# A change to a kernel

A Trainium2 kernel in raw Bass. Each change is traced through the code before it is run; then its result is given, and at the end why.

## The inputs

From the reference program:

~~~python
D_MODEL = 1024
BATCH = 1
SEQ = 256
DEPTH = 1
GRID_W = 64
CTX_LEN = 256
D_CONV = D_MODEL // 2
CONV_K = 3
D_SSM = D_MODEL // 2
SSM_GROUP = 16
N_GROUPS = D_SSM // SSM_GROUP
STATE = 64
N_DIR = 2
D_FF = -(-8 * D_MODEL // (3 * 256)) * 256
D_IN_PROJ = 3 * D_CONV + D_SSM + 2 * D_MODEL
SPLITS = [D_CONV, 2 * D_CONV, 3 * D_CONV, 3 * D_CONV + D_SSM, 3 * D_CONV + D_SSM + D_MODEL]
U_LO, U_HI = 3 * D_CONV, 3 * D_CONV + D_SSM
RMS_EPS = 1e-6
DT_MIN, DT_MAX = 1e-3, 1e-1
kernel_name = "hybrid_shortconv_s5_adaln_prefix_block"
~~~

The reference program's inputs, by name, type and shape:

~~~text
x: float32 [1, 256, 1024]
c: float32 [1, 1024]
ctx: float32 [1, 256, 1024]
c_ctx: float32 [1024]
w_mod: float32 [1, 1024, 6144]
b_mod: float32 [1, 6144]
norm1_g: float32 [1, 1024]
norm2_g: float32 [1, 1024]
w_in: float32 [1, 1024, 4096]
b_in: float32 [1, 4096]
conv_w: float32 [1, 3, 512]
w_out_a: float32 [1, 512, 1024]
lam_re: float32 [1, 2, 32, 64]
lam_im: float32 [1, 2, 32, 64]
log_dt: float32 [1, 2, 32]
b_re: float32 [1, 2, 32, 64, 16]
b_im: float32 [1, 2, 32, 64, 16]
c_re: float32 [1, 2, 32, 16, 64]
c_im: float32 [1, 2, 32, 16, 64]
d_skip: float32 [1, 512]
w_glu: float32 [1, 512, 2048]
b_glu: float32 [1, 2048]
w_o: float32 [1, 1024, 1024]
w_ff_in: float32 [1, 1024, 5632]
w_ff_out: float32 [1, 2816, 1024]
final_g: float32 [1024]
~~~

## The kernel

This version passes the check below. Parts that the changes do not touch are left out, as marked.

~~~python
from contextlib import ExitStack
import concourse.bass as bass
from concourse import mybir
ACT = mybir.ActivationFunctionType
ALU = mybir.AluOpType
F32 = mybir.dt.float32
F32R = mybir.dt.float32r
P = 128
D = 1024
KD = D // P
NT = 256
DC = D // 2
KC = DC // P
DFF = 2816
KF = DFF // P
GRID_W = 64
H = 16
NG = DC // H
NS = 64
DG = 2 * NG
CH = 8
NC = NT // CH
EPS = 1e-6
PI = 3.141592653589793
TWO_PI_HI, TWO_PI_MID = 6.28125, 0.0019350051879882812
TWO_PI_LO = 2 * PI - TWO_PI_HI - TWO_PI_MID
PI_BELOW = 3.1415925
ROUND = 1.5 * 2.0 ** 23
V_BMOD, V_BIN, V_BGLU, V_N1, V_N2, V_FG, V_CONV = 0, 48, 76, 92, 100, 108, 116
C_GB, C_GC, C_XIN, C_U, C_GA, C_GATEB = 0, DC, 2 * DC, 3 * DC, 4 * DC, 4 * DC + D
N_RAW = 3
UNIT = 2048
HALF = UNIT // 2
N_PIECE = 4
def build(nc, t, out, ctx):
    base = -(-nc.sbuf_base // 64) * 64
    def at(name, kb, shape, dt=F32):
        return nc.alloc_sbuf_tensor_at(name, shape, dt, offset=base + int(kb * 1024))
# ... lines 39 to 57 left out
    X = at("X", 104, [P, DG, 2 * NC])
# ... lines 59 to 65 left out
    toep = at("toep", 136, [P, NG, CH * H])
    acc_g2 = at("acc_g2", 140, [P, D])
    h2_hi = at("h2_hi", 136, [P, KD, NT], F32R)
    h2_lo = at("h2_lo", 144, [P, KD, NT], F32R)
    piece = at("piece", 152, [P, N_PIECE, D])
    par_b = at("par_b", 168, [P, 2, DG, H])
    par_c = at("par_c", 176, [P, 2, DG, H])
    h_hi = at("h_hi", 152, [P, KD, NT], F32R)
    h_lo = at("h_lo", 160, [P, KD, NT], F32R)
    ya = at("ya", 168, [P, KD, NT])
    sgb = at("sgb", 176, [P, KD, NT])
    a_hi = at("a_hi", 168, [P, 4, NT], F32R)
    a_lo = at("a_lo", 172, [P, 4, NT], F32R)
    silu_g = at("silu_g", 176, [P, 2, NT])
    gu = at("gu", 178, [P, 2, NT])
    e_re = at("e_re", 184, [P, 9, DG])
    e_im = at("e_im", 186.25, [P, 9, DG])
    tc = at("tc", 188.5, [P, 2, DG, CH])
    s_hi = at("s_hi", 184, [P, KC, NT], F32R)
    s_lo = at("s_lo", 188, [P, KC, NT], F32R)
    fin = at("fin", 184, [P, 2, D])
    sm = at("sm", 192.5, [P, 16, DG])
    tA = at("tA", 197, [P, 512])
    tB = at("tB", 199, [P, 512])
    s32 = at("s32", 197, [P, KC, NT])
    zrow = at("zrow", 180, [1, P + 512])
    mrg = at("mrg", 192.5, [P, 2, NT])
    yb = at("yb", 194.5, [P, 2, NT])
    sq = at("sq", 201, [P, 4, NT])
    bc = at("bc", 199, [P, 2, NT])
    gv = at("gv", 201, [P, 2, NT])
    cv = at("cv", 203, [P, 2, NT])
    y_rows = at("y_rows", 201, [P, CH, 8, H])
    sg = at("sg", 201, [P, 2, NT])
    end = [205.0]
    def small(name, cols, rows=P):
        end[0] += -(-cols // 8) * 8 / 256
        return at(name, end[0] - -(-cols // 8) * 8 / 256, [rows, cols])
    ident, ones, vecT = small("ident", P), small("ones", P), small("vecT", P)
    csil, bu, d_skip = small("csil", 16), small("bu", NG), small("d_skip", NG, H)
    sgn, halfpi, epsc = small("sgn", 1), small("halfpi", 1), small("epsc", 1)
    ssum, srow, rstd = small("ssum", 4), small("srow", 4), small("rstd", 4)
    mod1, gs1, mod2, gs2 = small("mod1", 32), small("gs1", 16), small("mod2", 32), small("gs2", 8)
    d_diag = at("d_diag", 196.5, [H, 8, H])
    assert end[0] <= 207.7, end[0]
    bank = [ctx.enter_context(nc.psum_tensor(f"bank{i}", [P, 512], F32)) for i in range(8)]
    r_dram = nc.dram_tensor("r_scratch", (NG, H, 240), F32, kind="Internal").ap()
    def sem(name):
        return ctx.enter_context(nc.semaphore(name))
    rows_in_s, lam_s, par_c_s, par_b_s, x_s, ctx_s, pack_s, xtok2_s, out_s, toep_s = (sem(n) for n in (
        "rows_loaded", "lam_loaded", "par_c_loaded", "par_b_loaded", "x_loaded", "ctx_loaded", "packs_loaded",
        "xtok2_loaded", "out_stored", "toep_loaded"))
    r_out_s = [sem(f"r_rows_stored{i}") for i in range(2)]
    raw_full = [sem(f"raw_full{i}") for i in range(N_RAW)]
    piece_full = [sem(f"piece_full{i}") for i in range(N_PIECE)]
    piece2_full = [sem(f"piece2_full{i}") for i in range(N_PIECE)]
    S = {n: sem(n) for n in (
        "mod_rows_ready mod1_T zeroed consts dt_ready lamdt_ready mag_ready trig_arg sin_done dve_step powers_ready "
        "rows_T csil_ready vec_ready sums_done sqrt_done rstd_ready x_scaled h_hi_ready h_lo_ready xn_mm xn_evac gs_ready h_ready "
        "piece_used_pe piece_used_dve acc_ready mod2_mm mod2_ready g2_mm g2_ready "
        "cpow_ready h_mm h_evac r_added u_mm u_rows u_T u_packed b_ready b_Tmm b_Tevac x_mm x_evac back_done rev_ready scan_done "
        "raw_used mm_done evac_act evac_dve ya_scaled y_mm y_evac s_T s_gelu s_hi_done s_ready "
        "hi_done lo_done sg_ready mrg_ready mul_done m_hi_done m_ready xT_mm xT_evac "
        "sq_ready ss_mm sqrt2_done t2_ready h2_hi_done h2_ready zrow_ready "
        "gate_mm up_mm silu_done prod_done a_hi_done act_ready fo_used x2_mm x2_ready sqf_ready xg_ready ssf_mm "
        "fin_T sqrt3_done rstd3_done fin_act fin_dve").split()}
    w_in, w_oa, w_glu, w_o, w_fi, w_fo = (t[n] for n in ("w_in", "w_out_a", "w_glu", "w_o", "w_ff_in", "w_ff_out"))
    def rows_of(w, col, n):
        return w[:, col:col + n].rearrange("(k p) n -> p k n", p=P)
    units = [(KD, [(0, 256, rows_of(w_in, C_U + 256 * q, 256))]) for q in range(2)]
    for q in range(2):
        units += [(KD, [(0, 256, rows_of(w_in, c + 256 * q, 256))]) for c in (C_GC, C_XIN, C_GB)]
    units += [(KC, [(0, 512, rows_of(w_oa, 512 * q, 512))]) for q in range(2)]
    units += [(KD, [(0, 256, rows_of(w_in, C_GA + 256 * q, 256))]) for q in range(8)]
    n_native = len(units) - 4
    units += [(KC, [(256 * j, 256, rows_of(w_glu, c + 256 * q, 256)) for j, c in enumerate((D, 0))]) for q in range(4)]
    units += [(KD, [(0, 256, rows_of(w_o, 256 * q, 256))]) for q in range(4)]
    n_pre = len(units)
    n_turn = KF // 2
    U0_GC, U0_OA, U0_GATE, U0_GLU, U0_WO = 2, 8, 10, 18, 22
    F_SPLIT = 2 * (n_native - U0_GATE)
    G0 = 2 * KD - F_SPLIT
    split0 = 2 * (n_pre - n_native)
    split1 = split0 + 4
    ffn_slot = [(n_pre + j) % N_RAW for j in range(3)]
# ... lines 151 to 156 left out
    def kview(ap, k):
        return ap.rearrange("p (k n) -> p k n", k=k)
    def half_of(buf, slot, half, k):
        n = UNIT // k // 2
        return kview(buf[slot][:, :], k)[:, :, half * n:half * n + n]
    conv_tiles = ["act", "act", "dve", "dve", "dve", "dve"] * 2
    evac_by = conv_tiles + ["act"] * 8 + ["act"] * 16 + ["act", "act", "dve", "dve"] * 4 + ["dve"] * 8
    T_OA, T_GATE, T_GLU, T_WO = 12, 20, 36, 52
    Y_AT, S_AT = 8, 10
    def evac_count(tile):
        by = evac_by[tile]
        return S["evac_" + by], evac_by[:tile + 1].count(by)
    def bias_of(col):
        c = V_BIN + (col // P if col < C_U else col // P - KC)
        return vecT[:, c:c + 1]
    def half_used(n):
        if n < G0:
            return T_GATE + F_SPLIT + n + 1
        n -= G0
        return T_GLU + 2 * n + 2 if n < 8 else T_WO + n - 8 + 1
    def h_banks(c):
        return (4, 7) if c % 2 else (5, 6)
    def mod_rest(m):
        return (m // 3, m % 3) if m < 24 else (m - 24, 3)
    def cut_of(n):
        q = n_native + n // 2
        return units[q][0] if q < n_pre else (KD, KD, 2)[q - n_pre]
    def unit_used(q):
        if q < U0_GC:
            return S["u_mm"], q + 1
        if q < U0_OA:
            return S["mm_done"], 2 * (q - U0_GC) + 2
        if q < U0_GATE:
            return S["mm_done"], T_OA + 4 * (q - U0_OA) + 4
        return S["mm_done"], T_GATE + 2 * (q - U0_GATE) + 2
# ... lines 192 to 197 left out
        def load_unit(q):
            slot, (k, parts) = q % N_RAW, units[q]
            old = q - N_RAW
            if old >= 0 and old < n_native:
                sp.wait_ge(*unit_used(old))
            elif old >= 0:
                sp.wait_ge(S["lo_done"], 2 * (old - n_native) + 2)
            for c0, n, src in parts:
                sp.dma_start(kview(raw[:, slot, :], k)[:, :, c0:c0 + n], src).then_inc(raw_full[slot], 16)
# ... lines 207 to 232 left out
        def load_ffn(j, turn, slot):
            if j < 2:
                src = w_fi[:, bass.ds(turn * 256 + j * DFF, 256)].rearrange("(k p) n -> p k n", p=P)
                sp.dma_start(kview(raw[:, slot, :], KD), src).then_inc(raw_full[slot], 16)
            else:
                src = w_fo[bass.ds(turn * 256, 256), :].rearrange("(k p) n -> p k n", p=P)
                sp.dma_start(kview(raw[:, slot, :], 2), src).then_inc(raw_full[slot], 16)
# ... lines 240 to 251 left out
        for tt in range(2):
# ... lines 253 to 257 left out
    def _(pool):
# ... lines 259 to 261 left out
        g.affine_select(out=ident[:, :], in_=ident[:, :], compare_op=ALU.not_equal, fill=1.0, base=0,
                        pattern=[[-1, P]], channel_multiplier=1).then_inc(S["consts"], 1)
        for i, (buf, rows, value) in enumerate(((ones, slice(0, P), 1.0), (halfpi, slice(0, P), PI / 2),
                                 (epsc, slice(0, P), EPS), (sgn, slice(0, NS), 1.0), (sgn, slice(NS, P), -1.0))):
            pool.wait_ge(S["consts"], i + 1)
            g.memset(buf[rows, :], value).then_inc(S["consts"], 1)
        def mod_piece(m):
            n, (k, c) = 16 + m, mod_rest(m)
            if m < N_PIECE:
                pool.wait_ge(S["piece_used_pe"], n - N_PIECE + 1)
            elif 24 <= m < 24 + N_PIECE:
                pool.wait_ge(S["mm_done"], T_GLU)
            else:
                pool.wait_ge(S["piece_used_dve"], m - N_PIECE + 1)
            pool.dma_start(piece[:, n % N_PIECE, :], t["w_mod"][k * P:(k + 1) * P, (2 + c) * D:(3 + c) * D]
                           ).then_inc(piece2_full[n % N_PIECE], 16)
        for m in range(24):
            mod_piece(m)
        for f in range(KD):
            pool.wait_ge(S["evac_act"], evac_count(T_GATE + f)[1])
            g.tensor_tensor(ya[:, f, :], ya[:, f, :], gv[:, f % 2, :], ALU.mult).then_inc(S["ya_scaled"], 1)
        pool.wait_ge(S["evac_act"], evac_count(T_GATE + 15)[1])
        pool.wait_ge(S["ya_scaled"], KD)
        pool.wait_ge(S["scan_done"], 1)
        for m in range(24, 28):
            mod_piece(m)
        for f in range(KD):
            pool.wait_ge(*evac_count(T_GLU + 4 * (f // 2) + 2 + f % 2))
            if f >= 2:
                pool.wait_ge(S["m_ready"], f - 1)
            if f == 4 or f == 6:
                mod_piece(26 + f // 2)
            g.tensor_tensor(mrg[:, f % 2, :], yb[:, f % 2, :], sgb[:, f, :], ALU.mult).then_inc(S["mul_done"], 1)
            pool.wait_ge(S["mul_done"], f + 1)
            g.tensor_tensor(mrg[:, f % 2, :], mrg[:, f % 2, :], ya[:, f, :], ALU.add).then_inc(S["mrg_ready"], 1)
        mod_piece(30)
        mod_piece(31)
        pool.wait_ge(S["mrg_ready"], KD)
        g.memset(zrow[:, :], 0.0).then_inc(S["zrow_ready"], 1)
    n_const = 6
    LR, LI, LD, DT, MAG, SN, CS, DEN, NR, FR, FI, T0, T1, T2, T3, T4, T5, T6 = range(18)
    AR = [LR, LI, LD, DT, MAG]
    QI = [SN, CS, DEN, NR, FR]
    @block.scalar
    def _(act):
        A, copy = nc.scalar.activation, nc.scalar.copy
        act.wait_ge(lam_s, 16)
        A(sm[:, DT, :], sm[:, LD, :], ACT.Exp).then_inc(S["dt_ready"], 1)
        act.wait_ge(S["rows_T"], 2)
        A(csil[:, :], bank[7][:, P:P + 16], ACT.Silu).then_inc(S["csil_ready"], 1)
        copy(vecT[:, :], bank[7][:, 0:P]).then_inc(S["vec_ready"], 1)
        act.wait_ge(S["lamdt_ready"], 1)
        A(sm[:, MAG, :], sm[:, T0, :], ACT.Exp).then_inc(S["mag_ready"], 1)
        act.wait_ge(S["consts"], n_const)
        act.wait_ge(S["trig_arg"], 1)
        A(sm[:, SN, :], sm[:, T1, :], ACT.Sin).then_inc(S["sin_done"], 1)
        A(sm[:, CS, :], sm[:, T2, :], ACT.Sin, bias=halfpi[:, 0:1], scale=-1.0).then_inc(S["sin_done"], 1)
        act.wait_ge(x_s, 16)
        for tt in range(4):
            if tt == 2:
# ... lines 322 to 328 left out
        for tt in range(4):
            A(xtok[:, tt, :], xtok[:, tt, :], ACT.Copy, scale=rstd[:, tt:tt + 1]).then_inc(S["x_scaled"], 1)
        for k in range(KD):
            act.wait_ge(S["xn_mm"], k + 1)
            copy(xnT[:, k, :], bank[k % 4][:, :]).then_inc(S["xn_evac"], 1)
        def h_rows(c):
            act.wait_ge(S["h_mm"], c + 1)
            if c % 2 == 0 and c >= 4:
                act.wait_ge(r_out_s[c // 2 % 2], 16)
            for b in range(2):
                src = bank[h_banks(c)[b]][0:H, :].rearrange("h (g n) -> h g n", g=4)
                dst = r_rows[:, c // 2 % 2, 4 * b:4 * b + 4, :]
                if c % 2 == 0:
                    copy(dst[:, :, 128:256], src).then_inc(S["h_evac"], 1)
                else:
                    copy(dst[:, :, 16:128], src[:, :, 0:112])
                    copy(dst[:, :, 0:16], src[:, :, 112:128]).then_inc(S["h_evac"], 1)
            if c % 2:
                act.wait_ge(S["r_added"], c // 2 + 1)
# ... lines 348 to 350 left out
        for b in range(2):
            copy(mod_rows[:, 512 * b:512 * (b + 1)], bank[4 + b][0:2, :]).then_inc(S["mod_rows_ready"], 1)
        act.wait_ge(S["gs_ready"], 1)
        act.wait_ge(S["xn_evac"], KD)
# ... lines 355 to 369 left out
        def b_T_evac(n):
            act.wait_ge(S["b_Tmm"], n + 1)
            if n >= 4:
                act.wait_ge(S["x_mm"], n - 3)
            copy(b_T[:, n % 4, :], bank[5 + n % 2][:, :]).then_inc(S["b_Tevac"], 1)
        def x_evac(n):
            act.wait_ge(S["x_mm"], n + 1)
            copy(X[:, 4 * n:4 * n + 4, :], bank[(4, 7)[n % 2]][:, 0:256].rearrange("p (g c) -> p g c", g=4)
                 ).then_inc(S["x_evac"], 1)
        def ssm_pair(i):
            if i < 8:
                b_T_evac(2 * i)
                b_T_evac(2 * i + 1)
            if i >= 1:
                x_evac(2 * i - 2)
                x_evac(2 * i - 1)
        def tile_bank(tile):
            act.wait_ge(S["mm_done"], tile + 1)
            return bank[tile % 4][:, 0:NT]
# ... lines 389 to 397 left out
        for f in range(KD):
            copy(ya[:, f, :], tile_bank(T_OA + f)).then_inc(S["evac_act"], 1)
        act.wait_ge(*evac_count(T_OA - 1))
        def gate_tile(f):
            if f >= KD:
                dst, c0 = sgb[:, f - KD, :], C_GATEB - D
            else:
                dst, c0 = gv[:, f % 2, :], C_GA
                if f >= 2:
                    act.wait_ge(S["ya_scaled"], f - 1)
            A(dst, tile_bank(T_GATE + f), ACT.Sigmoid, bias=bias_of(c0 + P * f)).then_inc(S["evac_act"], 1)
        def hi(n):
            q, half = n_native + n // 2, n % 2
            if q < n_pre:
                slot, k, need = q % N_RAW, units[q][0], raw_count[q]
            else:
                j = q - n_pre
                slot, k, need = ffn_slot[j], (KD, KD, 2)[j], ffn_raw0[ffn_slot[j]] + 16
            act.wait_ge(raw_full[slot], need)
            if n == 0:
                act.wait_ge(S["mm_done"], T_GATE)
            if n == 2:
                act.wait_ge(S["mod2_mm"], 1)
            if n == 4:
                act.wait_ge(S["mm_done"], T_GATE + F_SPLIT)
            if n >= 6:
                act.wait_ge(S["mm_done"], half_used(n - 6 if cut_of(n - 6) == cut_of(n) else (n - 6) | 1))
            ffn_half(slot, half, k)
        def ffn_half(slot, half, k):
            if k > 2:
                src, dst = half_of(raw_slot, slot, half, k), half_of(w_hi, slot, half, k)
            else:
                src, dst = (x[slot][:, half * HALF:(half + 1) * HALF] for x in (raw_slot, w_hi))
            copy(dst, src).then_inc(S["hi_done"], 1)
        for f in range(2 * KD):
            gate_tile(f)
            if f == 1:
                act.wait_ge(S["piece_used_dve"], 24)
                copy(h_hi[:, :, :].rearrange("p k (c j) -> p k c j", j=CH),
                     hT[:, :, :, 0, :].rearrange("p k j c -> p k c j")).then_inc(S["h_hi_ready"], 1)
            if f == Y_AT - 1:
                act.wait_ge(S["back_done"], 1)
                copy(p_rev[:, :, :], p_st[:, NG:, ::-1]).then_inc(S["rev_ready"], 1)
            if f == Y_AT:
                for b in range(2):
                    act.wait_ge(S["y_mm"], 1)
                    act.wait_ge(S["ya_scaled"], KD)
                    copy(y_rows[:, :, 4 * b:4 * b + 4, :].rearrange("p i g h -> p g i h"),
                         bank[5 + b][:, :].rearrange("p (g i h) -> p g i h", g=4, i=CH)).then_inc(S["y_evac"], 1)
            if f == S_AT:
# ... lines 448 to 452 left out
                act.wait_ge(S["s_gelu"], 2)
                copy(s_hi[:, :, :], s32[:, :, :]).then_inc(S["s_hi_done"], 1)
            for n in {4: (0,), 5: (1,), 6: (2,), 7: (3,), 8: (4,), 9: (5,), 10: (6,), 11: (7,), 12: (8,), 13: (9,), 14: (10,),
                      15: (11,)}.get(f, ()):
                hi(n)
        def m_hi_of(f):
            act.wait_ge(S["mrg_ready"], f + 1)
            copy(m_hi[:, f, :], mrg[:, f % 2, :]).then_inc(S["m_hi_done"], 1)
        for q in range(4):
            for f in range(2):
                if q:
                    act.wait_ge(*evac_count(T_GLU + 4 * q - 2 + f))
                b = V_BGLU + KD + 2 * q + f
                A(sg[:, f, :], tile_bank(T_GLU + 4 * q + f), ACT.Sigmoid, bias=vecT[:, b:b + 1]).then_inc(S["evac_act"], 1)
            if q == 0:
                hi(G0 + 4)
                hi(G0 + 5)
            else:
                m_hi_of(2 * q - 2)
                m_hi_of(2 * q - 1)
            hi(G0 + 6 + 2 * q)
            act.wait_ge(S["xT_mm"], q + 1)
            copy(xT[:, 2 * q:2 * q + 2, :], kview(bank[6 - q % 2][:, :], 2)).then_inc(S["xT_evac"], 1)
            hi(G0 + 7 + 2 * q)
        m_hi_of(6)
        m_hi_of(7)
        for f in range(KD):
            act.wait_ge(S["evac_dve"], evac_count(T_WO + f)[1])
            if f >= 4:
                act.wait_ge(S["ss_mm"], f - 3)
            A(sq[:, f % 4, :], x1T[:, f, :], ACT.Square).then_inc(S["sq_ready"], 1)
            for n in {1: (14, 15), 3: (16, 17), 4: (18,), 5: (19,)}.get(f, ()):
                hi(G0 + n)
        act.wait_ge(S["ss_mm"], KD)
        A(bc[:, 0, :], bank[4][:, 0:NT], ACT.Sqrt, bias=epsc[:, 0:1], scale=1.0 / D).then_inc(S["sqrt2_done"], 1)
        for k in range(KD):
            act.wait_ge(S["t2_ready"], k + 1)
            A(h2_hi[:, k, :], x1g[:, k, :], ACT.Identity, bias=mod2[:, KD + k:KD + k + 1]).then_inc(S["h2_hi_done"], 1)
        def act_turn(turn, first=False, last=False):
            for f in range(2):
                act.wait_ge(S["gate_mm"], turn * 2 + (f + 1))
                if first:
                    act.wait_ge(S["mrg_ready"], KD)
                else:
                    act.wait_ge(S["prod_done"], turn * 2 + (f - 1))
                A(silu_g[:, f, :], bank[f][:, 0:NT], ACT.Silu).then_inc(S["silu_done"], 1)
            for j in range(2 if last else 0, 3):
                slot = ffn_slot[0 if last else j]
                act.wait_ge(raw_full[slot], turn * 16 + (ffn_raw0[slot] + (32 if j < 2 or last else 16)))
                for half in range(2):
                    if j < 2:
                        act.wait_ge(S[("gate_mm", "up_mm")[j]], turn * 2 + (half + 1))
                    elif last:
# ... lines 506 to 510 left out
                    ffn_half(slot, half, (KD, KD, 2)[j])
        act_turn(0, first=True)
        with act.Fori(1, n_turn - 1) as turn:
            act_turn(turn)
        act_turn(n_turn - 1, last=True)
        for f in range(KD):
            act.wait_ge(S["x2_ready"], f + 1)
# ... lines 518 to 524 left out
        for tt in range(2):
            A(fin[:, tt, DC:D], bank[2 * tt + 1][:, :], ACT.Copy, scale=rstd[:, tt:tt + 1]).then_inc(S["fin_act"], 1)
    @block.vector
    def _(dve):
        v = nc.vector
        steps = [0]
        def step():
            steps[0] += 1
            return steps[0]
        def tt(o, a, b, op):
            return v.tensor_tensor(o, a, b, op)
        def stt(o, a, s, b, op0, op1):
            return v.scalar_tensor_tensor(out=o, in0=a, scalar=s, in1=b, op0=op0, op1=op1)
        def q(i):
            return sm[:, i, :]
        M, AD, SU = ALU.mult, ALU.add, ALU.subtract
# ... lines 541 to 543 left out
        dve.wait_ge(S["dve_step"], step())
        v.tensor_scalar(q(T2), q(T1), 1.0 / (2 * PI), ROUND, M, AD).then_inc(S["dve_step"], 1)
        dve.wait_ge(S["dve_step"], step())
        v.tensor_scalar(q(T2), q(T2), ROUND, None, SU).then_inc(S["dve_step"], 1)
        dve.wait_ge(S["dve_step"], step())
        for part in (TWO_PI_HI, TWO_PI_MID, TWO_PI_LO):
            stt(q(T1), q(T2), -part, q(T1), M, AD).then_inc(S["dve_step"], 1)
            dve.wait_ge(S["dve_step"], step())
        v.tensor_scalar(q(T1), q(T1), PI_BELOW, -PI_BELOW, ALU.min, ALU.max).then_inc(S["dve_step"], 1)
# ... lines 553 to 557 left out
        dve.wait_ge(S["dve_step"], step())
        tt(q(DEN), q(T3), q(T4), AD).then_inc(S["dve_step"], 1)
        dve.wait_ge(S["dve_step"], step())
        v.reciprocal(q(DEN), q(DEN)).then_inc(S["dve_step"], 1)
# ... lines 562 to 569 left out
        dve.wait_ge(S["dve_step"], step())
        v.tensor_scalar(q(NR), e_re[:, 1, :], -1.0, None, AD).then_inc(S["dve_step"], 1)
        dve.wait_ge(S["dve_step"], step())
        tt(q(T0), q(NR), q(LR), M)
# ... lines 574 to 583 left out
        def power(dst, n, by, src):
            def b(i):
                return e[i][:, by:by + 1, :].broadcast_to([P, n, DG])
# ... lines 587 to 595 left out
            tt(e_re[:, dst:dst + n, :], t_a, t_b, SU)
            tt(e_im[:, dst:dst + n, :], t_a2, t_b2, AD).then_inc(S["dve_step"], 1)
            dve.wait_ge(S["dve_step"], step())
        power(2, 1, 1, 1)
# ... lines 600 to 603 left out
        for d in range(2):
# ... lines 605 to 616 left out
            dve.wait_ge(S["dve_step"], step())
            tt(t_a2, t_a2, t_b2, AD).then_inc(S["dve_step"], 1)
            dve.wait_ge(S["dve_step"], step())
            v.tensor_scalar(o[0], t_a, sgn[:, 0:1], None, M)
# ... lines 621 to 624 left out
        def table(dst, par, dg, f0, f1, n_e):
            shape = [P, 4, n_e, H]
            t_a, t_b = (x[:, :].rearrange("p (g e h) -> p g e h", g=4, e=n_e) for x in (tA, tB))
            tt(t_a, par[:, 0, dg, None, :].broadcast_to(shape), f0[:, :, :, None].broadcast_to(shape), M)
            tt(t_b, par[:, 1, dg, None, :].broadcast_to(shape), f1[:, :, :, None].broadcast_to(shape), M).then_inc(S["dve_step"], 1)
            dve.wait_ge(S["dve_step"], step())
            return tt(dst, tA[:, :], tB[:, :], AD)
        dve.wait_ge(par_c_s, 16)
        dve.wait_ge(S["rows_T"], 2)
        def c_half(n):
            c, hh = n // 2, n % 2
            g0 = NG * (c % 2) + 8 * (c // 2) + 4 * hh
            dg = slice(g0, g0 + 4)
            table(c_pow[:, dg, :], par_c, dg, tc[:, 0, dg, :], tc[:, 1, dg, :], CH).then_inc(S["cpow_ready"], 1)
            dve.wait_ge(S["cpow_ready"], n + 1)
        def r_add(i):
            dve.wait_ge(pack_s, 32)
            if i:
                dve.wait_ge(S["r_added"], i)
            tt(d_diag[:, :, :], ident[0:H, None, 0:H].broadcast_to([H, 8, H]),
               d_skip[:, 8 * i:8 * i + 8, None].broadcast_to([H, 8, H]), M).then_inc(S["dve_step"], 1)
            dve.wait_ge(S["dve_step"], step())
            dve.wait_ge(S["h_evac"], 4 * i + 4)
            tt(r_rows[:, i % 2, :, 128:144], r_rows[:, i % 2, :, 128:144], r_rows[:, i % 2, :, 0:16], AD).then_inc(S["dve_step"], 1)
            dve.wait_ge(S["dve_step"], step())
            tt(r_rows[:, i % 2, :, 128:144], r_rows[:, i % 2, :, 128:144], d_diag[:, :, :], AD).then_inc(S["r_added"], 1)
        def b_chunk(n):
            dve.wait_ge(par_b_s, 16)
            if n < 2:
                dve.wait_ge(S["h_ready"], 2 * KD)
            if n >= 2:
                dve.wait_ge(S["b_Tmm"], n - 1)
            d = n // 8
            dg = slice(4 * n, 4 * n + 4)
            f = [(x[:, 8:0:-1, dg] if d == 0 else x[:, 1:9, dg]).rearrange("p e g -> p g e") for x in (e_re, e_im)]
            table(b_half[:, n % 2, :], par_b, dg, f[0], f[1], CH).then_inc(S["b_ready"], 1)
            dve.wait_ge(S["b_ready"], n + 1)
        def mod_acc_piece(m):
            n, (k, c) = 16 + m, mod_rest(m)
            dve.wait_ge(piece2_full[n % N_PIECE], 16 * (m // N_PIECE + 1))
            a = mod_acc[:, c * D:(c + 1) * D] if c < 3 else acc_g2[:, :]
            if k == 0:
                v.tensor_scalar(a, piece[:, n % N_PIECE, :], csil[:, 0:1], None, M).then_inc(S["piece_used_dve"], 1)
            else:
                dve.wait_ge(S["piece_used_dve"], m - 2 if c < 3 else m)
                stt(a, piece[:, n % N_PIECE, :], csil[:, k:k + 1], a, M, AD).then_inc(S["piece_used_dve"], 1)
        for n in range(9):
            c_half(n)
# ... lines 673 to 677 left out
        tt(mod1[:, :].rearrange("p (f s) -> p f s", s=2), bank[4][:, 0:32].rearrange("p (f s) -> p f s", s=2),
           vecT[:, V_BMOD:V_BMOD + 16, None].broadcast_to([P, 16, 2]), AD).then_inc(S["dve_step"], 1)
        dve.wait_ge(S["dve_step"], step())
        stt(gs1[:, :].rearrange("p (f s) -> p f s", s=2), mod1[:, 16:32].rearrange("p (f s) -> p f s", s=2), 1.0,
            vecT[:, V_N1:V_N1 + KD, None].broadcast_to([P, KD, 2]), AD, M).then_inc(S["gs_ready"], 1)
        c_half(9)
        for m in range(4):
# ... lines 685 to 705 left out
        for r in range(4):
            dve.wait_ge(S["u_T"], r + 1)
            shape = [P, 8, 2 * NC]
            tt(u_pack[:, 8 * r:8 * r + 8, :], bank[(4, 7)[r % 2]][:, :].rearrange("p (g c) -> p g c", g=8),
               bu[:, 8 * r:8 * r + 8, None].broadcast_to(shape), AD).then_inc(S["u_packed"], 1)
        def tile_bank(tile):
            dve.wait_ge(S["mm_done"], tile + 1)
            return bank[tile % 4][:, 0:NT]
        def conv_tile(tile):
            qq, i = tile // 6, tile % 6
            f = i % 2
            if i < 4:
# ... lines 718 to 725 left out
                rows = [x[:, f, :].rearrange("p (r c) -> p r c", c=GRID_W) for x in (gv, cv)]
                stt(rows[1][:, :, 1:], rows[0][:, :, :-1], tap[0], rows[1][:, :, 1:], M, AD).then_inc(S["dve_step"], 1)
                dve.wait_ge(S["dve_step"], step())
                stt(rows[1][:, :, :-1], rows[0][:, :, 1:], tap[2], rows[1][:, :, :-1], M, AD).then_inc(S["dve_step"], 1)
                dve.wait_ge(S["dve_step"], step())
            else:
# ... lines 732 to 746 left out
        for k in range(5):
            v.tensor_scalar(q(QI[k]), q(T0), sgn[:, 0:1], None, M).then_inc(S["dve_step"], 1)
            dve.wait_ge(S["dve_step"], step())
            if k < 4:
# ... lines 751 to 754 left out
                tt(q(AR[k + 1]), q(T1), q(T2), SU)
                tt(q(T0), q(T3), q(T3), AD).then_inc(S["dve_step"], 1)
                dve.wait_ge(S["dve_step"], step())
        def advance(src, add, dst, k, g0, n_g, n):
            shape = [P, n_g, n]
            gs = slice(g0, g0 + n_g)
            t_a, t_b = (x[:, 0:n_g * n].rearrange("p (g n) -> p g n", g=n_g) for x in (tA, tB))
            tt(t_a, src, sm[:, AR[k], gs, None].broadcast_to(shape), M)
            lo, up = slice(0, NS), slice(NS, P)
            tt(t_b[lo], src[up], sm[up, QI[k], gs, None].broadcast_to([NS, n_g, n]), M)
            tt(t_b[up], src[lo], sm[lo, QI[k], gs, None].broadcast_to([NS, n_g, n]), M).then_inc(S["dve_step"], 1)
            dve.wait_ge(S["dve_step"], step())
            tt(t_a, t_a, t_b, AD).then_inc(S["dve_step"], 1)
            dve.wait_ge(S["dve_step"], step())
            return tt(dst, t_a, add, AD)
# ... lines 770 to 779 left out
        dve.wait_ge(S["mod2_mm"], 1)
        tt(mod2[:, 0:24], bank[4][:, 0:24], vecT[:, V_BMOD + 16:V_BMOD + 40], AD).then_inc(S["mod2_ready"], 1)
        dve.wait_ge(S["mod2_ready"], 1)
        stt(gs2[:, :], mod2[:, 2 * KD:3 * KD], 1.0, vecT[:, V_N2:V_N2 + KD], AD, M).then_inc(S["dve_step"], 1)
        dve.wait_ge(S["dve_step"], step())
        last = X[:, :, 2 * NC - 1:2 * NC]
# ... lines 786 to 806 left out
        def lo(n):
            qq, half = n_native + n // 2, n % 2
            dve.wait_ge(S["hi_done"], n + 1)
            if qq < n_pre:
                split_lo(qq % N_RAW, half, units[qq][0])
            else:
                split_lo(ffn_slot[qq - n_pre], half, (KD, KD, 2)[qq - n_pre])
        def split_lo(slot, half, k):
            if k > 2:
                a, h_, o = (half_of(x, slot, half, k) for x in (raw_slot, w_hi, w_lo))
            else:
                a, h_, o = (x[slot][:, half * HALF:(half + 1) * HALF] for x in (raw_slot, w_hi, w_lo))
            tt(o, a, h_.bitcast(F32), SU).then_inc(S["lo_done"], 1)
# ... lines 820 to 828 left out
        def m_lo_of(f):
            dve.wait_ge(S["m_hi_done"], f + 1)
            tt(m_lo[:, f, :], mrg[:, f % 2, :], m_hi[:, f, :].bitcast(F32), SU).then_inc(S["m_ready"], 1)
        for qq in range(4):
# ... lines 833 to 838 left out
            for f in range(2):
                tile = T_GLU + 4 * qq + 2 + f
                dve.wait_ge(S["evac_act"], evac_count(tile - 2)[1])
                if qq:
                    dve.wait_ge(S["mul_done"], 2 * qq + f - 1)
                b = V_BGLU + 2 * qq + f
                stt(yb[:, f, :], tile_bank(tile), vecT[:, b:b + 1], sg[:, f, :], AD, M).then_inc(S["evac_dve"], 1)
            lo(G0 + 6 + 2 * qq)
            lo(G0 + 7 + 2 * qq)
            mod_acc_piece(24 + qq)
        m_lo_of(6)
        m_lo_of(7)
        dve.wait_ge(S["xT_evac"], 4)
        for m in range(28, 31):
            mod_acc_piece(m)
        for f in range(KD):
            stt(x1T[:, f, :], tile_bank(T_WO + f), mod2[:, f:f + 1], xT[:, f, :], M, AD).then_inc(S["evac_dve"], 1)
            for n in {3: (14, 15, 16, 17), 4: (18,), 5: (19,)}.get(f, ()):
                lo(G0 + n)
            if f == 3:
                mod_acc_piece(31)
        dve.wait_ge(S["g2_mm"], 1)
        tt(mod2[:, 24:32], bank[5][:, 0:8], vecT[:, V_BMOD + 40:V_BMOD + 48], AD).then_inc(S["g2_ready"], 1)
        dve.wait_ge(S["sqrt2_done"], 1)
        v.reciprocal(bc[:, 1, :], bc[:, 0, :]).then_inc(S["dve_step"], 1)
        dve.wait_ge(S["dve_step"], step())
        def norm2(k):
            stt(x1g[:, k, :], x1T[:, k, :], gs2[:, k:k + 1], bc[:, 1, :], M, M).then_inc(S["t2_ready"], 1)
        def h2_lo_of(k):
            dve.wait_ge(S["h2_hi_done"], k + 1)
            stt(h2_lo[:, k, :], x1g[:, k, :], mod2[:, KD + k:KD + k + 1], h2_hi[:, k, :].bitcast(F32), AD, SU
                ).then_inc(S["h2_ready"], 1)
        norm2(0)
        norm2(1)
        for k in range(KD):
            h2_lo_of(k)
            if k + 2 < KD:
                norm2(k + 2)
        def dve_turn(turn, first=False, last=False):
            def split(j):
                for half in range(2):
                    dve.wait_ge(S["hi_done"], turn * 6 + (split1 + 2 * j + half + 1 - (4 if last else 0)))
                    split_lo(ffn_slot[0 if last else j], half, (KD, KD, 2)[j])
            s0 = 2 if last else 0
# ... lines 883 to 898 left out
            if not last:
                split(2)
        dve_turn(0, first=True)
        with dve.Fori(1, n_turn - 1) as turn:
            dve_turn(turn)
        dve_turn(n_turn - 1, last=True)
        for f in range(KD):
            dve.wait_ge(S["x2_mm"], 2 * (f // 2) + 2)
            stt(x1T[:, f, :], bank[4 + f // 2][:, (f % 2) * NT:(f % 2 + 1) * NT], mod2[:, 3 * KD + f:3 * KD + f + 1],
                x1T[:, f, :], M, AD).then_inc(S["x2_ready"], 1)
            dve.wait_ge(S["x2_ready"], f + 1)
            v.tensor_scalar(x1g[:, f, :], x1T[:, f, :], vecT[:, V_FG + f:V_FG + f + 1], None, M).then_inc(S["xg_ready"], 1)
        dve.wait_ge(S["sqrt3_done"], 1)
        v.reciprocal(rstd[:, 0:2], srow[:, 0:2]).then_inc(S["rstd3_done"], 1)
# ... lines 913 to 917 left out
    def _(pe):
        mm = nc.tensor.matmul
# ... lines 920 to 923 left out
        def mod_part(n):
            pe.wait_ge(piece_full[n % N_PIECE], 16 * (n // N_PIECE + 1))
            if n == 1:
                pe.wait_ge(S["vec_ready"], 1)
            k = n // 2
            for j in range(2):
                last = mm(bank[4 + 2 * (n % 2) + j][0:2, :], csil[:, k:16:KD], piece[:, n % N_PIECE, 512 * j:512 * (j + 1)],
                          start=k == 0, stop=k == KD - 1)
            last.then_inc(S["piece_used_pe"], 1)
        def h_cols(c):
            pe.wait_ge(S["cpow_ready"], 2 * c + 2)
            pe.wait_ge(par_b_s, 16)
            if c == 1:
                pe.wait_ge(S["gs_ready"], 1)
            if c >= 2:
                pe.wait_ge(S["h_evac"], 2 * c - 2)
            for g in range(8):
                dg = NG * (c % 2) + 8 * (c // 2) + g
                last = mm(bank[h_banks(c)[g // 4]][0:H, (g % 4) * P:(g % 4 + 1) * P], par_b[:, 0, dg, :], c_pow[:, dg, :],
                          start=True, stop=True)
            last.then_inc(S["h_mm"], 1)
# ... lines 945 to 963 left out
        def raw_ready(q):
            pe.wait_ge(raw_full[q % N_RAW], raw_count[q])
# ... lines 966 to 979 left out
        def open_tile():
            n = tile[0]
            tile[0] += 1
            if n < 4:
                pe.wait_ge(S["u_rows"], 8 if n < 2 else 16)
            else:
                pe.wait_ge(*evac_count(n - 4))
            return bank[n % 4][:, 0:NT]
        def native(q, f, k_n, rhs):
            raw_ready(q)
            wv, o = kview(raw[:, q % N_RAW, :], k_n), open_tile()
            for k in range(k_n):
                last = mm(o, wv[:, k, f * P:(f + 1) * P], rhs[:, k], start=k == 0, stop=k == k_n - 1)
            last.then_inc(S["mm_done"], 1)
# ... lines 994 to 1037 left out
        for n in range(KD):
            native(U0_OA + n // 4, n % 4, KC, gbv)
            if n == 4:
                pe.wait_ge(S["piece_used_dve"], 24)
                pe.wait_ge(S["x_evac"], 16)
            for c in range(6 * n - 24, 6 * n - 18) if n >= 4 else ():
                last = mm(bank[4][:, c:c + 1], mod_acc[:, c * P:(c + 1) * P], ones[:, 0:1], start=True, stop=True)
        last.then_inc(S["mod2_mm"], 1)
        def ssm_output():
            pe.wait_ge(S["mod2_ready"], 1)
            pe.wait_ge(S["scan_done"], 1)
            pe.wait_ge(S["rev_ready"], 1)
            pe.wait_ge(toep_s, 16 * CH)
            for g in range(NG):
                gq, gr = g // 8, g % 8
                o = bank[5 + gr // 4][NC * gq:NC * gq + NC, (gr % 4) * P:(gr % 4 + 1) * P]
                mm(o, u_pack[:, g, 0:NC], toep[:, g, :], start=True, stop=False)
                mm(o, p_st[:, g, :], c_pow[:, g, :], start=False, stop=False)
                last = mm(o, p_rev[:, g, :], c_pow[:, NG + g, :], start=False, stop=True)
            last.then_inc(S["y_mm"], 1)
        def ssm_output_T():
            pe.wait_ge(S["y_evac"], 2)
            for i in range(CH):
                last = nc.tensor.transpose(bank[(4, 7)[i // 4]][:, (i % 4) * P:(i % 4 + 1) * P],
                                           y_rows[:, i, :, :].rearrange("p g h -> p (g h)"), ident[:, :])
            last.then_inc(S["s_T"], 1)
        def three(o, wh, wl, xh, xl, first, final):
            mm(o, wh, xh, start=first, stop=False, skip_group_check=True)
            mm(o, wh, xl, start=False, stop=False, skip_group_check=True)
            return mm(o, wl, xh, start=False, stop=final, skip_group_check=True)
        def split_tile(slot, half, f, k_n, x_hi, x_lo):
            o = open_tile()
            wh, wl = (half_of(x, slot, half, k_n)[:, :, f * P:(f + 1) * P] for x in (w_hi, w_lo))
            for k in range(k_n):
                last = three(o, wh[:, k, :], wl[:, k, :], x_hi[:, k, :], x_lo[:, k, :], k == 0, k == k_n - 1)
            last.then_inc(S["mm_done"], 1)
# ... lines 1074 to 1085 left out
        for q in range(4):
# ... lines 1087 to 1092 left out
            if q >= 2:
                pe.wait_ge(S["xT_evac"], q - 1)
            for k in range(2):
                for tt in range(2):
                    last = nc.tensor.transpose(bank[6 - q % 2][:, k * NT + tt * P:k * NT + (tt + 1) * P],
                                               xtok2[:, tt, (2 * q + k) * P:(2 * q + k + 1) * P], ident[:, :])
            last.then_inc(S["xT_mm"], 1)
        def sum_squares(f):
            pe.wait_ge(S["sq_ready"], f + 1)
            mm(bank[4][:, 0:NT], ones[:, :], sq[:, f % 4, :], start=f == 0, stop=f == KD - 1).then_inc(S["ss_mm"], 1)
        o4 = [open_tile() for f in range(4)]
        for k0, k1 in ((0, 6), (6, KD)):
            for f in range(4):
                pe.wait_ge(S["lo_done"], G0 + 8 + f + 1)
                wh, wl = (half_of(x, (U0_WO + f // 2) % N_RAW, f % 2, KD) for x in (w_hi, w_lo))
                for k in range(k0, k1):
                    if f == 0:
                        pe.wait_ge(S["m_ready"], k + 1)
                    last = three(o4[f], wh[:, k, :], wl[:, k, :], m_hi[:, k, :], m_lo[:, k, :], k == 0, k == KD - 1)
                if k1 == KD:
                    last.then_inc(S["mm_done"], 1)
        for f in range(4, KD):
            pe.wait_ge(S["lo_done"], G0 + 8 + f + 1)
            split_tile((U0_WO + f // 2) % N_RAW, f % 2, 0, KD, m_hi, m_lo)
            for f2 in ((0, 1), (2, 3), (4,), (5,))[f - 4]:
                sum_squares(f2)
        pe.wait_ge(S["piece_used_dve"], 32)
        pe.wait_ge(S["xT_evac"], 4)
        for c in range(KD):
            last = mm(bank[5][:, c:c + 1], acc_g2[:, c * P:(c + 1) * P], ones[:, 0:1], start=True, stop=True)
        last.then_inc(S["g2_mm"], 1)
        sum_squares(KD - 2)
        sum_squares(KD - 1)
        pe.wait_ge(S["sqrt2_done"], 1)
        pe.wait_ge(S["xT_evac"], 4)
        pe.wait_ge(S["g2_ready"], 1)
        pe.wait_ge(S["zrow_ready"], 1)
        for b in range(4, 8):
            mm(bank[b][:, :], zrow[:, 0:P], zrow[:, P:], start=True, stop=False, skip_group_check=True)
        def ffn_up(k_ready, done):
            for j in range(2):
                for f in range(2):
                    done(j, f)
                    wh, wl = (half_of(x, ffn_slot[j], f, KD) for x in (w_hi, w_lo))
                    for k in range(KD):
                        if k_ready and j == f == 0:
                            pe.wait_ge(S["h2_ready"], k + 1)
                        last = three(bank[2 * j + f][:, 0:NT], wh[:, k, :], wl[:, k, :], h2_hi[:, k, :], h2_lo[:, k, :],
                                     k == 0, k == KD - 1)
                    last.then_inc(S[("gate_mm", "up_mm")[j]], 1)
        def out_parts(f, e, slot):
            return (x[slot][:, f * HALF + e * P:f * HALF + (e + 1) * P] for x in (w_hi, w_lo))
        def acc(e):
            return bank[4 + e // 2][:, (e % 2) * NT:(e % 2 + 1) * NT]
        def first_waits(j, f):
            pe.wait_ge(S["lo_done"], split0 + 2 * j + f + 1)
            pe.wait_ge(*evac_count(T_WO + 4 + 2 * j + f))
        ffn_up(True, first_waits)
        with pe.Fori(1, n_turn) as turn:
            def waits(j, f):
                pe.wait_ge(S["lo_done"], turn * 6 + (split1 - 6 + 2 * j + f + 1))
                pe.wait_ge(S[("silu_done", "prod_done")[j]], turn * 2 + (f - 1))
            ffn_up(False, waits)
            for f in range(2):
                pe.wait_ge(S["act_ready"], turn * 2 + (f - 1))
                pe.wait_ge(S["lo_done"], turn * 6 + (split1 - 6 + 4 + f + 1))
                for e in range(KD):
                    wh, wl = out_parts(f, e, ffn_slot[2])
                    last = three(acc(e), wh, wl, a_hi[:, f, :], a_lo[:, f, :], False, False)
                last.then_inc(S["fo_used"], 1)
        pe.wait_ge(S["act_ready"], 2 * n_turn)
        pe.wait_ge(S["lo_done"], split1 + 6 * (n_turn - 1) + 2)
        def fin_T(f):
            pe.wait_ge(S["xg_ready"], f + 1)
            for tt in range(2):
                last = nc.tensor.transpose(bank[2 * tt + f // 4][:, (f % 4) * P:(f % 4 + 1) * P],
                                           x1g[:, f, tt * P:(tt + 1) * P], ident[:, :])
            last.then_inc(S["fin_T"], 1)
        def fin_squares(f):
            pe.wait_ge(S["sqf_ready"], f + 1)
            if f == 0:
                pe.wait_ge(S["x2_ready"], 2)
            for tt in range(2):
                last = mm(bank[4][:, tt:tt + 1], sq[:, f % 4, tt * P:(tt + 1) * P], ones[:, 0:1],
                          start=f == 0 and tt == 0, stop=f == KD - 1, skip_group_check=True)
            last.then_inc(S["ssf_mm"], 1)
        for e in range(KD):
            for f in range(2):
                wh, wl = out_parts(f, e, ffn_slot[0])
                last = three(acc(e), wh, wl, a_hi[:, 2 + f, :], a_lo[:, 2 + f, :], False, f == 1)
            last.then_inc(S["x2_mm"], 1)
            if e >= 3:
# ... lines 1185 to 1189 left out
def kernel(**inputs):
# ... lines 1191 to 1200 left out
    def rows(z):
        z = z.reshape(DG, NS).T
        return np.concatenate([z, z])
    def b_rows(re, im):
        re, im = (z.reshape(DG, NS, H).transpose(1, 0, 2) for z in (re, im))
        return np.stack([np.concatenate([re, im]), np.concatenate([im, re])], axis=1)
    log_dt = np.repeat(a["log_dt"][0].reshape(1, DG), P, axis=0)
    ins = {
# ... lines 1209 to 1213 left out
        "bu_pack": np.tile(a["b_in"][0][C_U:C_U + DC].reshape(NG, H).T, (CH, 1)),
# ... lines 1215 to 1218 left out
    for name, z in ins.items():
        z = np.ascontiguousarray(z)
        arrays[f"in_{name}"] = z
        t[name] = nc.dram_tensor(f"in_{name}", z.shape, mybir.dt.from_np(z.dtype), kind="ExternalInput").ap()
    out = nc.dram_tensor("out", (NT, D), F32, kind="ExternalOutput").ap()
# ... lines 1224 to 1228 left out
~~~

## The check

Each version is built for the chip and then run in the instruction-level simulator with its race detector on. The run must end, and the outputs must be finite and agree with the reference within bounds. A version can fail by a data race, a semaphore race, a deadlock, NaN or inf, wrong values, a read of memory that it has not written, or a refusal by the build. The simulator fills memory that was never written with NaN and refuses most reads of bytes that still belong to an earlier tile. The race detector takes semaphore waits and drains, with what follows from them, as order. Queue order serves between TensorE's matmuls and transposes, except in the row-tile case below; on another engine it does not order a compute instruction's write after an earlier compute instruction's read, whatever the distance. It also counts as data races, when nothing orders them, two engines on one PSUM bank and 32-partition quadrant, reads included; two matmuls from different row tiles of one tiling mode into one bank and quadrant; and two Pool instructions in which different Q7 cores both read or both write the same 16 partitions, the cores being counted from each operand's start partition. A wait on an engine's compute instruction covers its earlier compute instructions. Most reads of SBUF or PSUM bytes last written under another tensor's name are refused, padding included.

## Change 1, to the kernel above

~~~diff
--- before.py
+++ after.py
@@ -88,7 +88,7 @@
     tA = at("tA", 197, [P, 512])
     tB = at("tB", 199, [P, 512])
     s32 = at("s32", 197, [P, KC, NT])
-    zrow = at("zrow", 180, [1, P + 512])
+    zrow = at("zrow", 180, [1, P + 512], F32R)
     mrg = at("mrg", 192.5, [P, 2, NT])
     yb = at("yb", 194.5, [P, 2, NT])
     sq = at("sq", 201, [P, 4, NT])
@@ -857,8 +857,9 @@
                 lo(G0 + n)
             if f == 3:
                 mod_acc_piece(31)
-        dve.wait_ge(S["g2_mm"], 1)
-        tt(mod2[:, 24:32], bank[5][:, 0:8], vecT[:, V_BMOD + 40:V_BMOD + 48], AD).then_inc(S["g2_ready"], 1)
+            if f == 6:
+                dve.wait_ge(S["g2_mm"], 1)
+                tt(mod2[:, 24:32], bank[5][:, 0:8], vecT[:, V_BMOD + 40:V_BMOD + 48], AD).then_inc(S["g2_ready"], 1)
         dve.wait_ge(S["sqrt2_done"], 1)
         v.reciprocal(bc[:, 1, :], bc[:, 0, :]).then_inc(S["dve_step"], 1)
         dve.wait_ge(S["dve_step"], step())
@@ -1116,18 +1117,19 @@
             split_tile((U0_WO + f // 2) % N_RAW, f % 2, 0, KD, m_hi, m_lo)
             for f2 in ((0, 1), (2, 3), (4,), (5,))[f - 4]:
                 sum_squares(f2)
-        pe.wait_ge(S["piece_used_dve"], 32)
-        pe.wait_ge(S["xT_evac"], 4)
-        for c in range(KD):
-            last = mm(bank[5][:, c:c + 1], acc_g2[:, c * P:(c + 1) * P], ones[:, 0:1], start=True, stop=True)
-        last.then_inc(S["g2_mm"], 1)
+            if f == 6:
+                pe.wait_ge(S["piece_used_dve"], 32)
+                pe.wait_ge(S["xT_evac"], 4)
+                for c in range(KD):
+                    last = mm(bank[5][:, c:c + 1], acc_g2[:, c * P:(c + 1) * P], ones[:, 0:1], start=True, stop=True)
+                last.then_inc(S["g2_mm"], 1)
         sum_squares(KD - 2)
         sum_squares(KD - 1)
-        pe.wait_ge(S["sqrt2_done"], 1)
-        pe.wait_ge(S["xT_evac"], 4)
+        pe.wait_ge(S["zrow_ready"], 1)
         pe.wait_ge(S["g2_ready"], 1)
-        pe.wait_ge(S["zrow_ready"], 1)
-        for b in range(4, 8):
+        for b in (5, 6, 7, 4):
+            if b == 4:
+                pe.wait_ge(S["sqrt2_done"], 1)
             mm(bank[b][:, :], zrow[:, 0:P], zrow[:, P:], start=True, stop=False, skip_group_check=True)
         def ffn_up(k_ready, done):
             for j in range(2):
~~~

### Trace

1. The diff, hunk by hunk.
   - Hunk 1: `zrow`, [1, 640] at 180 KiB, goes from F32 to F32R, so the Pool memset and the four zeroing matmuls see the new dtype.
   - Hunk 2 (DVE): the `g2_mm` wait and the `mod2[:, 24:32]` add from `bank[5]` move from after the `T_WO` loop into its trip f = 6.
   - Hunk 3a (PE): the eight `acc_g2` matmuls into `bank[5]`, with waits on `piece_used_dve` and `xT_evac`, move into trip f = 6 of the loop over 4..7.
   - Hunk 3b (PE): the second `xT_evac` wait goes. The zeroing order becomes 5, 6, 7, 4, and `sqrt2_done` is awaited only before bank 4.

2. Constants. The units before GLU number 2 + 6 + 2 + 8 = 18, so `n_native` = 14. With GLU and WO, `n_pre` = 26. `F_SPLIT` = 8 and `G0` = 8. `T_WO` = 52, so WO tiles are 52..59 and f = 6 is tile 58.

3. Does `zrow` as F32R keep its bytes and owner? F32R is 4 bytes per element, as the overlay of h2_hi's 8 KiB shows, so 640 elements fill 180 to 182.5 KiB as before. The earlier owner is `sgb` (176 to 184), rows f = 4..6. Its reader is the Pool multiply, and Pool waits `pool.wait_ge(S["mrg_ready"], KD)` before the memset. `gu` ends at 180 and `silu_g` at 178, so no FFN buffer covers zrow. `g.memset(zrow[:, :], 0.0)` writes all 640 under the name zrow, and `zrow_ready` still precedes the matmuls. Bytes and name close.

4. Are the operands legal? Both `zrow[:, 0:P]` and `zrow[:, P:]` become F32R, so the matmul has no mixed pair. The output is [128, 512] fp32, one bank, K = 1. Later `three` matmuls into those banks also use F32R operands with fp32 output. The writer is a Pool memset to SBUF with an F32R destination, and the value 0.0 is exact in any rounding. The Trainium skill gives memset as a Pool operation and does not say whether float32r is excluded as its dtype. In the printed lines the other F32R tiles are written by copies, activations and DVE arithmetic, never memset. This stays a residual build risk rather than a shown fault.

5. Does the early g2 block on PE deadlock? PE at f = 6 waits `lo_done` at 8 + 8 + 6 + 1 = 23, which is lo(22) = `lo(G0 + 14)`, issued by DVE in its f = 3 trip. Tile 58 opens on the evacuation of tile 54, DVE f = 2. Then `sum_squares(4)` needs `sq_ready` 5, the ACT Square of f = 4, which needs DVE's f = 4 evacuation and `ss_mm` 1. `ss_mm` 1 comes from PE f = 4. All of this precedes the new wait.

6. Next, `pe.wait_ge(S["piece_used_dve"], 32)`. The 32nd increment is `mod_acc_piece(31)` in DVE's f = 3 trip. Its data is Pool's `mod_piece(31)`, which waits `piece_used_dve` at 28, reached by piece 27 in the GLU loop at qq = 3. Pool reaches it after its mrg loop without needing g2. `xT_evac` 4 is also earlier than ACT's Square loop. So nothing in PE's new wait depends on g2.

7. DVE side, f by f.
   - f = 4: `lo(G0 + 18)` = lo(26) needs hi(26), which waits `mm_done` at `half_used(20)` = 52 + 12 - 8 + 1 = 57, i.e. tile 56, PE f = 4.
   - f = 5: lo(27) needs hi(27), which waits `mm_done` 58, tile 57, PE f = 5.
   - f = 6: the stt needs `mm_done` 59, which PE gives in `split_tile` before its g2 block. DVE then waits `g2_mm`, and PE raises it after steps 5 and 6.
   - f = 7: tile 59 needs PE's f = 7, which waits tile 55's evacuation (DVE f = 3) and `lo_done` 24, already given in DVE's f = 3 trip.

   There is no cycle.

8. Could ACT close a cycle? Square 6 waits evac_dve of tile 58, incremented before DVE's `g2_mm` wait, and `ss_mm` 3. Square 7 waits tile 59's evacuation, after g2 on DVE. PE's `sum_squares(5)` after f = 7 needs only Square 5. Then 6 and 7 follow in the same order as ACT. `sqrt2_done` waits `ss_mm` 8. It closes.

9. Bank 5 in the new place. PE writes columns 0..7 with `start=True`, while bank 4 has the sum-of-squares group open. The Trainium skill's PSUM page says the first matmul clears bits of its own 2 KiB bank only, so bank 4's partial sums keep their bits. ACT's last read of bank 5 is the xT copy for odd q, covered by the moved `xT_evac` wait at 4. While DVE reads bank 5, PE's f = 7 uses bank 59 % 4 = 3 and `sum_squares` uses bank 4. No bank is shared.

10. `acc_g2` bytes: 140 to 144 KiB lie inside `h2_hi` (136 to 144). ACT writes h2_hi only after `t2_ready`, which follows `sqrt2_done`, which follows `ss_mm` 8. The g2 matmuls are still earlier on PE than those squares, and a wait on the later PE instruction covers them. It closes. Reading acc_g2 after `piece_used_dve` 32 follows its last write.

11. `mod2[:, 24:32]` is written earlier on DVE. The stt of f = 7 reads `mod2[:, 7:8]`, h2 reads columns 8..15, so these are disjoint bytes. The readers of 24..31 wait `x2_mm`, behind PE's `g2_ready` wait. No semaphore changes its incrementer; each still has one count.

12. Zeroing without `sqrt2_done` first, bank by bank.
   - Bank 5: DVE's read is covered by `g2_ready`.
   - Bank 6: ACT's last xT copy (q = 2) is covered by `xT_evac` 4, awaited by PE at f = 6; the removed second wait repeated that value.
   - Bank 7: its last printed PE use is `ssm_output_T`, ahead of `s32` and the GLU. ACT's `s_hi` copy waits `s_gelu` 2 and is followed on ACT by the xT copies. The lines that read bank 7 for s are left out, but if they are ACT's, `xT_evac` 4 covers them, and the wait for `s_gelu` 2 extends this to a DVE reader that raises it.
   - Bank 4: ACT's Sqrt read is covered by `if b == 4: pe.wait_ge(S["sqrt2_done"], 1)`.

   While ACT reads bank 4, PE touches 5, 6 and 7 only.

13. Is a row-tile clash opened by the K = 1 matmul? Earlier full-height writes to bank 5 are complete through `g2_ready`, those to 6 through `xT_evac`, and those to 4 through `sqrt2_done`. Bank 7 is followed by the s evacuation before GLU. The FFN's accumulating writes come much later, after `act_ready`. Values are zeros, has_written bits are set over all columns and partitions, and the accumulation starts from 0 as before.

14. Forecast. No deadlock, race or stale read follows from the printed lines. The riskiest new access is the zeroing of bank 7 ahead of `sqrt2_done`, closed by the `xT_evac` wait at 4 in trip f = 6. What remains is whether the build accepts the F32R memset of step 4. A pass is expected.

Verdict before the run: it passes the check (chance of passing: 72 in 100).

### Result

The version was refused by the build.

~~~text
AssertionError: memset: ap has dtype dt.float32r, which MEMSET cannot write (the compiler back end fails NEFF generation with NCC_IXCG864, an ISA check); memset a float32 bitcast of the access pattern instead, ap.bitcast(dt.float32), which fills it with the constant's float32 bits (a float32r matmul truncates the low 12 mantissa bits of whatever the tile holds)
  line 1227, in kernel: build(nc, t, out, ctx)
  line 257, in build: @block.gpsimd
  line 300, in _: g.memset(zrow[:, :], 0.0).then_inc(S["zrow_ready"], 1)
~~~

## Trying a fix

Step 4 of the trace named the F32R memset of `zrow` as the remaining build risk, and the message confirms it: MEMSET cannot write dt.float32r, raised at line 300. The repair must write the same 640 zeros through a float32 bitcast and leave the tile F32R for the matmuls.

~~~diff
--- before.py
+++ after.py
@@ -298,5 +298,5 @@
         mod_piece(31)
         pool.wait_ge(S["mrg_ready"], KD)
-        g.memset(zrow[:, :], 0.0).then_inc(S["zrow_ready"], 1)
+        g.memset(zrow[:, :].bitcast(F32), 0.0).then_inc(S["zrow_ready"], 1)
     n_const = 6
     LR, LI, LD, DT, MAG, SN, CS, DEN, NR, FR, FI, T0, T1, T2, T3, T4, T5, T6 = range(18)
~~~

The memset now has a float32 destination over the same bytes under the name `zrow`, as the message advises, and the bits of 0.0 are zero in either dtype, so truncation loses nothing. `h_.bitcast(F32)` is already used on F32R tiles. The other printed memsets write F32 tiles. The remaining risk is what the build refusal hid: the moved g2 block, the new zeroing order, or an F32R matmul with K = 1. The trace's waits for these close on the printed lines. Chance of passing: 85 in 100.

The patched version passed the check.

The run confirms that the build accepts the memset through `bitcast(F32)` and that the moved g2 block, the new zeroing order and the F32R matmul with K = 1 pass together; the patched version was not run on a chip. The patch cures the fault, adds no order and gives up nothing of the change. No other printed memset needs mending. The run tested no moved hunk alone. For bank 7 the waits do not close on the printed lines alone, as the try has it: the lines that read that bank for s are left out, so that point rests on them and on the run that passed.

## Why change 1 failed

The deciding rule comes from the build's message: a memset cannot take an access pattern of dtype float32r as its destination, and the value written does not matter.

The pattern takes its dtype from the tensor. Before the change, `zrow` had the F32 default of `at`, and that declaration protected Pool's `g.memset(zrow[:, :], 0.0)`.

The trace in hindsight. Step 4 went wrong, though it stood on the right line. It asked whether float32r "is excluded as its dtype" for a memset, noted that the other F32R tiles in the printed lines are written by "copies, activations and DVE arithmetic, never memset", and then closed it as "a residual build risk rather than a shown fault". Step 14 did name it as what remains, but wrongly forecast a pass.

The point that 0.0 is exact in any rounding answered a question of values, while the open question was whether the instruction accepts the dtype. The printed code gave the hint but not the rule: `h_hi`, `s_hi`, `m_hi` and `h2_hi` are all filled by `copy` or `A`, and the constants filled by `g.memset`, such as `ones` and `epsc`, carry the F32 default of `at`, to which `small` passes no dtype.

Steps 5 to 13 hold on recount for the moved waits, but what steps 12 and 13 say of bank 7 rests on lines that are left out. The patched version keeps those moves, and its run showed no second fault.

To carry over. When a change alters a tile's dtype, check the instruction that fills it as well as the matmul that reads it: a memset cannot write float32r, so a memset that fills such a tile must not take its float32r access pattern as it is; a float32 bitcast of the access pattern, as the message advises, serves.
